# A change to a kernel

A Trainium2 kernel in raw Bass. Each change is traced through the code before it is run; then its result is given, and at the end why.

## The inputs

From the reference program:

~~~python
D_MODEL = 1024
BATCH = 1
SEQ = 256
DEPTH = 2
DEC_BATCH = 1
DEC_SEQ = 64
PAST_LEN = 512
CHUNK = 64
Q_BLOCK = 128
N_MIXERS = 2
N_DIFF_LAYERS = (DEPTH + 1) // 2
N_FOX_LAYERS = DEPTH // 2
DIFF_HEADS = 8
DIFF_HD = D_MODEL // (2 * DIFF_HEADS)
FOX_HEADS = 16
FOX_HD = D_MODEL // FOX_HEADS
N_GROUPS = 4
EXPERTS_PER_GROUP = 4
N_EXPERTS = N_GROUPS * EXPERTS_PER_GROUP
TOP_K_IN_GROUP = 2
D_EXPERT = 512
EPS = 1e-6
NEG_INF = -1e30
kernel_name = 'hybrid_diff_fox_hmoe_stream_step'
~~~

The reference program's inputs, by name, type and shape:

~~~text
x_prompt: float32 [1, 256, 1024]
x_sample: float32 [1, 64, 1024]
cache_diff_k: float32 [1, 1, 512, 8, 128]
cache_diff_v: float32 [1, 1, 512, 8, 128]
cache_fox_k: float32 [1, 1, 512, 16, 64]
cache_fox_v: float32 [1, 1, 512, 16, 64]
cache_fox_logf: float32 [1, 1, 512, 16]
norm_mix: float32 [2, 1024]
norm_ffn: float32 [2, 1024]
diff_w_in: float32 [1, 1024, 3072]
diff_w_out: float32 [1, 1024, 1024]
diff_q_norm: float32 [1, 64]
diff_k_norm: float32 [1, 64]
diff_lambda_q1: float32 [1, 64]
diff_lambda_k1: float32 [1, 64]
diff_lambda_q2: float32 [1, 64]
diff_lambda_k2: float32 [1, 64]
diff_subln: float32 [1, 128]
fox_w_in: float32 [1, 1024, 4112]
fox_b_f: float32 [1, 16]
fox_w_out: float32 [1, 1024, 1024]
fox_q_norm: float32 [1, 64]
fox_k_norm: float32 [1, 64]
moe_w_group: float32 [2, 1024, 4]
moe_b_group: float32 [2, 4]
moe_w_expert: float32 [2, 1024, 16]
moe_b_expert: float32 [2, 16]
moe_w_gate: float32 [2, 16, 1024, 512]
moe_w_up: float32 [2, 16, 1024, 512]
moe_w_down: float32 [2, 16, 512, 1024]
~~~

## The kernel

This version passes the check below. Parts that the changes do not touch are left out, as marked.

~~~python
from contextlib import ExitStack
import math
import numpy as np
import concourse.bass as bass
from concourse import mybir
F32 = mybir.dt.float32
F32R = mybir.dt.float32r
I32 = mybir.dt.int32
ALU = mybir.AluOpType
ACT = mybir.ActivationFunctionType
AX = mybir.AxisListType.X
P = 128
D = 1024
SEQ, DEC, PAST = 256, 64, 512
TILES = 3
TOK = TILES * P
KB = D // P
HD = 64
PAIRS = D // P
FOX_HEADS = 16
GROUPS, PER_GROUP, EXPERTS = 4, 4, 16
# ... lines 22 to 28 left out
PTILES = PAST // P
SMALL = 9
RAW, HI, EXTRA = 6, 4, 5
SLOTS = RAW + HI + EXTRA
# ... lines 33 to 37 left out
OUT_BLOCKS = D // F
MPAIRS = EXPERTS // 2
# ... lines 40 to 43 left out
C_ID, C_IOTA, C_TRI, C_BEFORE, C_AFTER, C_ONE = (i * P for i in range(6))
# ... lines 45 to 72 left out
def plan():
    tenant, uses = [0] * SLOTS, [0] * SLOTS
    count = [0, 0]
    ins, outs, moe = [], [], []
    def place(slot, end):
        U = Unit()
# ... lines 79 to 85 left out
    for l in range(2):
        units = []
        for q in range(2 * IN_BLOCKS[l] + 2 * OUT_BLOCKS):
            slot = q % RAW
            if l == 1 and q >= GATE_UNIT:
                slot = (q - GATE_UNIT) % 4
            U = place(slot, count[0] + 1)
            U.p = count[1]
            count[1] += 1
            U.hslot = q % HI
            U.hfree = tenant[RAW + U.hslot]
            tenant[RAW + U.hslot] = U.end
            units.append(U)
        ins.append(units[:2 * IN_BLOCKS[l]])
        outs.append(units[2 * IN_BLOCKS[l]:])
        attention = ins[l][-1].end
        begun = count[0]
        layer = []
        for c in range(6 * MPAIRS):
# ... lines 105 to 112 stand in the diff
            layer.append(couple)
        moe.append(layer)
    return ins, outs, moe
IN, OUT, MOE = plan()
def build(nc, A):
    with ExitStack() as ctx:
        S = lambda name: ctx.enter_context(nc.semaphore(name))
# ... lines 120 to 128 left out
        w_raw = sb("w_raw", [P, RAW, UNIT])
        w_lo = sb("w_lo", [P, RAW, UNIT], F32R, offset=ring_at)
# ... lines 131 to 135 left out
        w_hi = sb("w_hi", [P, HI, UNIT], F32R)
        w_more = sb("w_more", [P, HI, UNIT], F32, offset=hi_at)
        x = sb("x", [P, TILES, D])
        cst = sb("cst", [P, C_WIDTH])
        ident = cst[:, C_ID:C_ID + P]
        iota = cst[:, C_IOTA:C_IOTA + P]
        tri = cst[:, C_TRI:C_TRI + P]
        before = cst[:, C_BEFORE:C_BEFORE + P]
        after = cst[:, C_AFTER:C_AFTER + P]
# ... lines 145 to 149 left out
        gain = sb("gain", [P, 2, D])
# ... lines 151 to 161 left out
        pick_heads = sb("pick_heads", [FOX_HEADS, PAIRS, P], F32R)
        w_f = sb("w_f", [P, KB, FOX_HEADS])
        w_f_hi = sb("w_f_hi", [P, KB, FOX_HEADS], F32R)
        w_f_lo = sb("w_f_lo", [P, KB, FOX_HEADS], F32R)
        lf = sb("lf", [P, 7, TILES * FOX_HEADS])
        logf = sb("logf", [P, TILES, FOX_HEADS])
        logf_past = sb("logf_past", [P, PTILES, FOX_HEADS])
# ... lines 169 to 171 left out
        b_forget = sb("b_forget", [P, FOX_HEADS])
        ident_r = sb("ident_r", [P, FOX_HEADS], F32R)
# ... lines 174 to 190 left out
        h = sb("h", [P, TILES, D])
        o = sb("o", [P, TILES, D], offset=h_at)
        low_rows = sb("low_rows", [DEC, 2, F], offset=h_at + 8 * D)
# ... lines 194 to 198 left out
        f_rows = sb("f_rows", [FOX_HEADS, TOK], offset=kT_past_at)
        q_diag = sb("q_diag", [P, PAIRS, P])
        qT_at = at[0]
        qT = sb("qT", [P, PAIRS, SEQ])
        kT_new_at = at[0]
        kT_new = sb("kT_new", [P, PAIRS, SEQ + DEC])
        v_new_at = at[0]
        v_new = sb("v_new", [P, TILES, D])
        low_out = sb("low_out", [DEC, 2, F], offset=v_new_at + 8 * D)
        qk_at = at[0]
        qk = sb("qk", [P, 2, TILES, F])
        gate = sb("gate", [P, TILES, D], offset=qk_at)
# ... lines 211 to 213 left out
        off_hi = sb("off_hi", [FOX_HEADS, 832], F32R, offset=gain_at)
        off_lo = sb("off_lo", [FOX_HEADS, 832], F32R, offset=gain_at + 4 * D)
# ... lines 216 to 219 left out
        y_hi = sb("y_hi", [P, D], F32R, offset=region + 8 * D)
        x_slots = sb("x_slots", [P, D], offset=gain_at + 4 * D)
# ... lines 222 to 265 left out
        per_layer = dict(
            sq0=3, rstd0=3, h_ready0=3, tr0=6, hi0=6, lo0=6, proj_done=12, low_moved=6, low_added=6, qk_sq=12, qk_ms=12, qk_r=4, qk_n1=12,
            qk_normed=12, qk_tr=12, qk_evac=12, v_copied=6, g_acc=0, g_low=0, g_low_added=0, g_done=0, o_gated=0, k_stored=16 * 2 * TILES, v_stored=16 * TILES,
            k_loaded0=64, k_loaded1=64, v_loaded0=64, v_loaded1=64,
            q_zeroed=1, bias_ready=8, alibi=16, past_tr=8, past_ev=8, scores_done=24, max_done=24, neg_done=24, exp_done=24,
            mixed=24, dT_done=24, dT_copied=24, pv_done=24, o_done=24, o_zeroed=1, o_sqd=24, o_r=24, o_normed=24, o_tr=6,
# ... lines 272 to 275 left out
        L = {name: S(name) for name in per_layer}
# ... lines 277 to 279 left out
        fox = {name: S(f"fox_{name}") for name in ("wf_loaded", "lp_loaded", "wf_hi", "wf_lo", "f_done", "f_z", "f_exp",
                                                   "logf_ready", "logf_stored", "heads_ready", "off_done", "off_hi", "off_lo")}
        stores_done = S("stores_done")
        W_IN = [A["diff_w_in"][0], A["fox_w_in"][0]]
        W_OUT = [A["diff_w_out"][0], A["fox_w_out"][0]]
        K_CACHE = [A["cache_diff_k"].rearrange("a b s h d -> (a b s) (h d)"), A["cache_fox_k"].rearrange("a b s h d -> (a b s) (h d)")]
        V_CACHE = [A["cache_diff_v"].rearrange("a b s h d -> (a b s) (h d)"), A["cache_fox_v"].rearrange("a b s h d -> (a b s) (h d)")]
        K_OUT = [[A[n].rearrange("a b s h d -> (a b s) (h d)") for n in ("new_diff_k_prompt", "new_diff_k_sample")],
                 [A[n].rearrange("a b s h d -> (a b s) (h d)") for n in ("new_fox_k_prompt", "new_fox_k_sample")]]
        V_OUT = [[A[n].rearrange("a b s h d -> (a b s) (h d)") for n in ("new_diff_v_prompt", "new_diff_v_sample")],
                 [A[n].rearrange("a b s h d -> (a b s) (h d)") for n in ("new_fox_v_prompt", "new_fox_v_sample")]]
        x_p = A["x_prompt"][0]
        x_s = A["x_sample"][0]
        def token_rows(prompt, sample, t):
            return prompt[t * P:(t + 1) * P, :] if t < 2 else sample[0:DEC, :]
        def items():
            for j in range(3 * PAIRS):
# ... lines 297 to 322 left out
        def src_moe(l, e, kind, half):
            name = {"g": "moe_w_gate", "u": "moe_w_up", "d": "moe_w_down"}[kind]
            w = A[name][l]
# ... lines 326 to 332 left out
        def buffer(slot):
            if slot < RAW:
                return w_raw[:, slot, :]
            return w_more[:, slot - RAW, :] if slot < RAW + HI else w_extra[slot - RAW - HI][:, :]
        def couple(l, i, kind, half):
            return MOE[l][6 * i + 2 * "gud".index(kind) + half]
        def matrix_end(l, i, kind):
            return couple(l, i, kind, 1)[1].end
        OVER_SLOTS = [RAW + HI + i for i in range(EXTRA)] + [4]
        block = ctx.enter_context(nc.Block())
        @block.sync
        def _(sp):
            for t in range(TILES):
                sp.dma_start(x[0:ROWS[t], t, :], token_rows(x_p, x_s, t)).then_inc(x_loaded[t], 16)
            sp.dma_start(gain[:, 0, :], A["norm_mix"][0, :].partition_broadcast(P)).then_inc(gain_loaded[0][0], 16)
            sp.dma_start(ident, A["c_consts"][:, C_ID:C_ID + P]).then_inc(ident_loaded, 16)
# ... lines 349 to 353 left out
            def load_in(l, blocks):
                for b in blocks:
                    if l == 0 and b == 1:
                        sp.dma_start(cst[:, C_ID + P:], A["c_consts"][:, C_ID + P:]).then_inc(const_loaded, 16)
                    for half in range(2):
                        load_unit(IN[l][2 * b + half], src_proj(W_IN[l], b, half), F)
            def load_experts(l):
# ... lines 361 to 366 stand in the diff
                                    attention_over = True
                                    sp.wait_ge(L["pv_done"], BEFORE[l]["pv_done"] + 3 * PAIRS)
                                    sp.wait_ge(L["v_stored"], BEFORE[l]["v_stored"] + 16 * TILES)
                                load_unit(U, src_moe(l, 2 * i + j, kind, half))
            for l in range(2):
                load_in(l, range(2 * l, IN_BLOCKS[l]))
                for b in range(OUT_BLOCKS):
# ... lines 374 to 381 stand in the diff
                    sp.wait_ge(units_used, MOE[l][-1][1].end)
                    with sp.Fori(0, EXPERTS) as e:
                        for j, (kind, half) in enumerate([("g", 0), ("g", 1), ("u", 0), ("u", 1), ("d", 0), ("d", 1)]):
                            sp.wait_ge(OV[l]["over_used"], e * 18 + 13 + j)
                            sp.dma_start(buffer(OVER_SLOTS[j]), src_moe(l, e, kind, half)).then_inc(OV[l]["over_load"], 16)
                    sp.wait_ge(OV[l]["over_x"], EXPERTS * TILES)
            for t in range(TILES):
                sp.wait_ge(L["x_added"], 2 * 3 * MPAIRS - 3 + t + 1)
                sp.dma_start(token_rows(A["y_prompt"][0], A["y_sample"][0], t), x[0:ROWS[t], t, :]).then_inc(stores_done, 16)
            sp.wait_ge(stores_done, 16 * TILES)
        @block.gpsimd
        def _(pool):
# ... lines 394 to 396 left out
            qk_gains = [
                (qk_gain[:, 0, :], A["diff_q_norm"][0, :].partition_broadcast(P)),
                (qk_gain[:, 1, :], A["diff_k_norm"][0, :].partition_broadcast(P)),
                (qk_gain[:, 2, :], A["fox_q_norm"][0, :].partition_broadcast(P)),
                (qk_gain[:, 3, :], A["fox_k_norm"][0, :].partition_broadcast(P)),
            ]
            head_vectors = [
                (subln[:, :], A["diff_subln"][0, :].partition_broadcast(P)),
                (lamv[:, 0, :], A["diff_lambda_q1"][0, :].partition_broadcast(P)),
                (lamv[:, 1, :], A["diff_lambda_k1"][0, :].partition_broadcast(P)),
                (lamv[:, 2, :], A["diff_lambda_q2"][0, :].partition_broadcast(P)),
                (lamv[:, 3, :], A["diff_lambda_k2"][0, :].partition_broadcast(P)),
            ]
            small = [(b_forget[:, :], A["fox_b_f"][0, :].partition_broadcast(P))]
            for l in range(2):
                small += [
                    (w_router[:, l, :, 0:4], A["moe_w_group"][l].rearrange("(p k) n -> p k n", p=P)),
                    (w_router[:, l, :, 4:20], A["moe_w_expert"][l].rearrange("(p k) n -> p k n", p=P)),
                    (b_router[:, l, 0:4], A["moe_b_group"][l, :].partition_broadcast(P)),
                    (b_router[:, l, 4:20], A["moe_b_expert"][l, :].partition_broadcast(P)),
                ]
            assert len(small) == SMALL
            def rms(B, squares, done):
                for t in range(TILES):
                    ts = slice(t, t + 1)
                    pool.wait_ge(L[squares], B[squares] + t + 1)
                    link(pool, "pool", pool.tensor_scalar(mean[:, ts], ss[:, ts], 1.0 / D, EPS, ALU.mult, ALU.add))
                    pool.tensor_tensor(rstd[:, ts], mean[:, ts], neghalf[:, 0:1], ALU.pow).then_inc(L[done], 1)
            for l in range(2):
                B = BEFORE[l]
                if l == 0:
                    for dst, src in qk_gains:
# ... lines 429 to 437 stand in the diff
                        pool.wait_ge(L["past_tr"], B["past_tr"] + p - 1)
                    pool.dma_start(k_past[:, p % 2, :, :], K_CACHE[l][:, cols].rearrange("(i p) n -> p i n", p=P)).then_inc(L[f"k_loaded{p % 2}"], 16)
                def load_values(p):
                    cols = slice(p * P, (p + 1) * P)
                    if p >= 2:
                        pool.wait_ge(L["pv_done"], B["pv_done"] + 3 * (p - 2) + 3)
# ... lines 444 to 447 left out
                if l == 0:
                    for dst, src in head_vectors:
                        pool.dma_start(dst, src).then_inc(lam_loaded, 16)
                    pool.dma_start(dist[:, :], A["c_dist"]).then_inc(L["alibi"], 16)
                    pool.dma_start(gain[:, 1, :], A["norm_ffn"][0, :].partition_broadcast(P)).then_inc(gain_loaded[0][1], 16)
                    pool.wait_ge(L["h_ready0"], B["h_ready0"] + TILES)
                    pool.dma_start(gain[:, 0, :], A["norm_mix"][1, :].partition_broadcast(P)).then_inc(gain_loaded[1][0], 16)
# ... lines 455 to 470 left out
                if l == 1:
                    pool.wait_ge(fox["logf_ready"], 1)
                    for t in range(TILES):
                        prompt, sample = (A[n].rearrange("a b s h -> (a b s) h") for n in ("new_fox_logf_prompt", "new_fox_logf_sample"))
                        pool.dma_start(token_rows(prompt, sample, t), logf[0:ROWS[t], t, :]).then_inc(fox["logf_stored"], 16)
                    pool.wait_ge(units_used, IN[l][10].end)
                    pool.dma_start(mask[:, :], A["c_mask"]).then_inc(L["alibi"], 16)
# ... lines 478 to 480 left out
                def head_rms(c0, c1):
                    m, r = ms[0][:, c0:c1], rr[0][:, c0:c1]
                    k = (1.0 - LAMBDA_INIT) ** 2
                    pool.wait_ge(L["o_sqd"], B["o_sqd"] + c1)
# ... lines 485 to 488 left out
                for p in range(2, PAIRS):
                    if p + 2 < PAIRS:
                        load_keys(p + 2)
                    load_values(p)
                    if l == 0:
                        head_rms(3 * (p - 2), 3 * (p - 1))
                if l == 0:
# ... lines 496 to 501 stand in the diff
                rms(B, "sq1", "rstd1")
                pool.wait_ge(L["k_stored"], B["k_stored"] + 16 * 2 * TILES)
                pool.wait_ge(L["v_stored"], B["v_stored"] + 16 * TILES)
                if l == 1:
                    pool.wait_ge(fox["logf_stored"], 16 * TILES)
                pool.wait_ge(OV[l]["flag_ready"], 1)
# ... lines 508 to 511 left out
        def _(act):
            A_ = nc.scalar.activation
            def split_hi(U):
                act.wait_ge(raw_ready[U.slot], U.arrivals)
                if U.hfree:
                    act.wait_ge(units_used, U.hfree)
                A_(w_hi[:, U.hslot, :], w_raw[:, U.slot, :], ACT.Copy).then_inc(hi_ready, 1)
            for l in range(2):
                B = BEFORE[l]
                for t in range(TILES):
                    if l == 0:
                        act.wait_ge(x_loaded[t], 16)
# ... lines 524 to 545 stand in the diff
                        act.wait_ge(L["qk_tr"], B["qk_tr"] + i + 1)
                        bank = ps[:, 6 + i % 2, :].rearrange("p (k n) -> p k n", k=4)
                        pr = slice(4 * (b % 2), 4 * (b % 2) + 4)
                        if b < 2 and t < 2:
                            A_(qT[:, pr, t * P:(t + 1) * P], bank, ACT.Copy).then_inc(L["qk_evac"], 1)
                        elif b < 2:
                            act.wait_ge(L["q_zeroed"], B["q_zeroed"] + 1)
                            A_(q_diag[0:HD, pr, 0:DEC], bank[0:HD, :, 0:DEC], ACT.Copy)
                            A_(q_diag[HD:P, pr, DEC:P], bank[HD:P, :, 0:DEC], ACT.Copy).then_inc(L["qk_evac"], 1)
                        else:
                            n = ROWS[t]
                            A_(kT_new[:, pr, t * P:t * P + n], bank[:, :, 0:n], ACT.Copy).then_inc(L["qk_evac"], 1)
                def alibi(p):
                    if p >= 2:
                        act.wait_ge(L["max_done"], B["max_done"] + 3 * (p - 2) + 3)
                    A_(bias[:, p % 2, :], dist[:, :], ACT.Copy, scale=2.0 ** -(p + 1)).then_inc(L["bias_ready"], 1)
                proj = IN[l] + OUT[l]
                for b in range(QKV_BLOCKS):
                    kind = in_kind(b)
                    split_hi(proj[2 * b + 4])
                    if l == 1 and b == 0:
                        act.wait_ge(fox["f_done"], 1)
                        A_(f_rows[:, :], ps[0:FOX_HEADS, 7, 0:TOK], ACT.Copy).then_inc(fox["wf_hi"], 1)
                    for t in range(TILES):
                        wait_sum(act, B, "proj_done", IN[l], b, t)
                        n, src = ROWS[t], acc(b, t)
                        if t == 2:
                            if b == 0:
                                act.wait_ge(L["tr0"], B["tr0"] + 2 * TILES)
                            elif 2 <= b <= 5:
# ... lines 576 to 579 left out
                            A_(low_rows[:, b % 2, :], acc(b, t)[DEC:P, :], ACT.Copy).then_inc(L["low_moved"], 1)
                            if l == 1 and b == 1:
                                act.wait_ge(fox["off_done"], 1)
                                A_(off_hi[:, 0:320], ps[0:FOX_HEADS, 7, 0:320], ACT.Copy, scale=-1.0 / SCALE).then_inc(fox["off_hi"], 1)
                                A_(off_hi[:, 320:832], ps[0:FOX_HEADS, 6, 0:512], ACT.Copy, scale=1.0 / SCALE).then_inc(fox["off_hi"], 1)
# ... lines 585 to 588 left out
                        if kind in "qk":
# ... lines 590 to 592 left out
                        else:
                            A_(v_new[0:n, t, (b - 4) * F:(b - 3) * F], src[0:n, :], ACT.Copy).then_inc(L["v_copied"], 1)
                    if b < QKV_BLOCKS - 1:
                        split_hi(proj[2 * b + 5])
                    if l == 1 and b == 0:
                        act.wait_ge(fox["f_z"], 1)
                        A_(lf[:, 2, :], lf[:, 1, :], ACT.Exp, scale=-1.0).then_inc(fox["f_exp"], 1)
# ... lines 600 to 603 left out
                def gate_exp(j):
# ... lines 605 to 612 left out
                    else:
                        act.wait_ge(units_used, IN[1][GATE_UNIT + 2 * b + 1].end)
                        A_(gate[0:DEC, t, cols], ps[DEC:P, GATE_BANK, :], ACT.Copy).then_inc(L["g_low"], 1)
# ... lines 616 to 619 left out
                def square_head(j, p, t):
                    act.wait_ge(L["o_done"], B["o_done"] + j + 1)
                    if j >= 2:
                        act.wait_ge(L["o_sqd"], B["o_sqd"] + j - 1)
                    A_(o_sq[:, j % 2, :], o[:, t, p * P:(p + 1) * P], ACT.Square, accum_out=ms[0][:, j:j + 1]).then_inc(L["o_sqd"], 1)
                def past_keys(p):
                    act.wait_ge(L["past_tr"], B["past_tr"] + p + 1)
                    A_(kT_past[:, p % 2, :], ps[:, 5, :], ACT.Copy).then_inc(L["past_ev"], 1)
# ... lines 628 to 634 left out
                def copy_dT(j, p, t):
# ... lines 636 to 639 left out
                    if t < 2:
                        n = KEYS[t] * (1 if l == 0 else 2)
                        A_(dT[:, j % 2, 0:n], bank[:, 0:n], ACT.Copy).then_inc(L["dT_copied"], 1)
                    else:
                        A_(dT[:, j % 2, 0:4 * q], bank[:, 0:4 * q], ACT.Copy)
                        A_(dT[0:DEC, j % 2, 4 * q:5 * q], new_keys_T(j, l), ACT.Copy).then_inc(L["dT_copied"], 1)
# ... lines 646 to 648 left out
                if l == 0:
                    alibi(1)
                    for j, p, t in its:
                        if j + 1 < len(its):
                            exps(j + 1, its[j + 1][2])
                        if t == 1 and p + 1 < PAIRS:
# ... lines 655 to 657 left out
                        if t == 0 and 1 <= p < PAIRS - 1:
# ... lines 659 to 664 left out
                else:
                    for j, p, t in its:
                        if j + 1 < len(its):
                            exps(j + 1, its[j + 1][2])
                        if t == 1 and p + 1 < PAIRS:
# ... lines 670 to 672 left out
                        if j == 2:
                            split_hi(IN[1][GATE_UNIT + 3])
                        if j in (13, 16):
                            split_hi(OUT[1][(j - 13) // 3])
# ... lines 677 to 679 left out
                for i in range(2 * TILES):
# ... lines 681 to 683 left out
                    A_(dst, src, ACT.Copy).then_inc(L["o_hi"], 1)
                def move_out(b):
# ... lines 686 to 688 left out
                    A_(low_out[:, b, :], acc(b, 2)[DEC:P, :], ACT.Copy).then_inc(L["low_out_moved"], 1)
                if l == 1:
                    split_hi(OUT[l][2])
                split_hi(OUT[l][3])
                move_out(0)
                for t in range(TILES):
# ... lines 695 to 697 left out
                    if t == 0:
                        act.wait_ge(L["k_stored"], B["k_stored"] + 16 * 2 * TILES)
                        act.wait_ge(L["v_stored"], B["v_stored"] + 16 * TILES)
                        if l == 1:
                            act.wait_ge(fox["logf_stored"], 16 * TILES)
                    A_(h2[:, t, :], x[:, t, :], ACT.Square, accum_out=ss[:, t:t + 1]).then_inc(L["sq1"], 1)
                for t in range(TILES):
                    for half in range(2):
                        i = 2 * t + half
                        act.wait_ge(L["tr1"], B["tr1"] + i + 1)
                        A_(h2T[:, 4 * half:4 * half + 4, t * P:(t + 1) * P], ps[:, i, :].rearrange("p (k n) -> p k n", k=4), ACT.Copy).then_inc(L["ev1"], 1)
                for t in range(TILES):
                    A_(h2_hi[:, t, :], h2[:, t, :], ACT.Copy).then_inc(L["h2hi"], 1)
# ... lines 711 to 714 left out
                def copy_slots(i):
                    act.wait_ge(L["gathered"], B["gathered"] + 2 * i + 1)
                    A_(x_slots[:, 0:F], ps[:, 5, :], ACT.Copy).then_inc(L["slots_act"], 1)
                def slots_T(i):
                    act.wait_ge(L["slots_tr"], B["slots_tr"] + 2 * i + 1)
                    A_(xT[:, i % 2, 0:4, :].rearrange("p k n -> p (k n)"), ps[:, 5, :], ACT.Copy).then_inc(L["x_act"], 1)
                def copy_pickT(i):
                    act.wait_ge(L["pT_done"], B["pT_done"] + i + 1)
                    A_(pickT[:, i % 2, :, :].rearrange("p t n -> p (t n)"), ps[:, 7, 64:448], ACT.Copy).then_inc(L["pickT_ready"], 1)
                def outputs_hi(i):
                    for c in range(2):
# ... lines 726 to 729 left out
                        A_(y_hi[:, c * F:(c + 1) * F], ps[:, 3 + c, :], ACT.Copy).then_inc(L["y_hi"], 1)
# ... lines 731 to 733 left out
                for i in range(MPAIRS):
                    if i >= 1:
                        outputs_hi(i - 1)
                        act.wait_ge(L["hT_done"], B["hT_done"] + i)
                    act.wait_ge(units_used, matrix_end(l, i, "g"))
                    A_(hid[:, :], ps[:, 0, :], ACT.Silu).then_inc(L["silu_done"], 1)
# ... lines 740 to 747 stand in the diff
                act.wait_ge(OV[l]["flag_ready"], 1)
                flag_v = act.value_load(flag[0:1, 0:1])
                with act.If(flag_v > 0):
                    for i in range(2 * TILES):
                        t, half = divmod(i, 2)
                        act.wait_ge(OV[l]["over_tr"], i + 1)
                        A_(h2T[:, 4 * half:4 * half + 4, t * P:(t + 1) * P], ps[:, i, :].rearrange("p (k n) -> p k n", k=4), ACT.Copy).then_inc(OV[l]["over_act"], 1)
                    with act.Fori(0, EXPERTS) as e:
                        for t in range(TILES):
# ... lines 757 to 759 left out
                            A_(hidT[:, :, :].rearrange("p k n -> p (k n)"), ps[:, 2, :], ACT.Copy).then_inc(OV[l]["over_ht"], 1)
                            act.wait_ge(OV[l]["over_x"], e * TILES + t + 1)
        @block.tensor
        def _(pe):
# ... lines 764 to 768 left out
            def stay_busy(bank, n):
                for _ in range(n):
                    mm(ps[:, bank, 0:256], ident, cst[:, 0:256], start=True, stop=True)
# ... lines 772 to 777 left out
            def transposes(B, src, ready, done, counts=(1, 2, 3), tiles=range(TILES), spread=False):
                for i in range(2 * tiles[0], 2 * tiles[-1] + 2):
                    t, half = divmod(i, 2)
                    pe.wait_ge(L[ready], B[ready] + counts[t])
                    for k in range(4):
                        c = (4 * half + k) * P
                        block = every(src[:, t, :], 4 * half + k, KB) if spread else src[:, t, c:c + P]
                        ins = tr(ps[:, i, k * P:(k + 1) * P], block, ident)
                    ins.then_inc(L[done], 1)
            def project(B, units, b, a_hi, a_lo, low, done, free, last_transposes, between=None):
                for half in range(2):
                    U = units[2 * b + half]
# ... lines 790 to 811 left out
                        between()
            pe.wait_ge(ident_loaded, 16)
            for l in range(2):
                B = BEFORE[l]
                transposes(B, h, "h_ready0", "tr0", tiles=(0, 1))
                def last_in():
                    transposes(B, h, "h_ready0", "tr0", tiles=(2,))
                def forget_logits():
                    pe.wait_ge(fox["wf_lo"], 1)
                    out = ps[0:FOX_HEADS, 7, :]
                    for kb in range(KB):
                        mm(out[:, 0:TOK], w_f_hi[:, kb, :], hT_hi[:, kb, :], start=(kb == 0), stop=False)
                        mm(out[:, 0:2 * P], w_f_hi[:, kb, :], hT_lo[:, kb, 0:2 * P], start=False, stop=False)
                        ins = mm(out[:, 0:2 * P + DEC], w_f_lo[:, kb, :], hT_hi[:, kb, 0:2 * P + DEC], start=False, stop=(kb == KB - 1))
                    ins.then_inc(fox["f_done"], 1)
                def forget_rows_T():
                    pe.wait_ge(fox["wf_lo"], 2)
                    for t in range(TILES):
                        ins = tr(ps[:, 7, t * 16:(t + 1) * 16], f_rows[:, t * P:(t + 1) * P], ident[0:FOX_HEADS, 0:FOX_HEADS])
                    ins.then_inc(fox["f_done"], 1)
                def key_offsets():
                    pe.wait_ge(fox["logf_ready"], 1)
                    pe.wait_ge(fox["lp_loaded"], 16)
                    off = ps[0:FOX_HEADS, 7, :]
# ... lines 836 to 839 left out
                    for i in range(PTILES):
                        out = ps[0:FOX_HEADS, 6, i * P:(i + 1) * P]
                        ins = mm(out, logf_past[:, i, :], after, start=True, stop=(i == PTILES - 1))
                        for k in range(i + 1, PTILES):
                            ins = mm(out, logf_past[:, k, :], ones, start=False, stop=(k == PTILES - 1))
                    ins.then_inc(fox["off_done"], 1)
                def free_in(b, t):
                    if b >= 2 and t == 2:
                        pe.wait_ge(L["low_added"], B["low_added"] + b - 1)
                    elif b >= 2:
                        pe.wait_ge(L["qk_n1"], B["qk_n1"] + 3 * (b - 2) + t + 1)
                def transpose_qk(b):
                    for t in range(TILES):
# ... lines 853 to 856 left out
                        elif l == 1:
                            pe.wait_ge(fox["off_lo"], 2)
                        n = ROWS[t]
                        for k in range(4):
                            ins = tr(ps[:, 6 + i % 2, k * P:k * P + n], qk[0:n, b % 2, t, k * P:(k + 1) * P], ident[0:n, 0:n])
                        ins.then_inc(L["qk_tr"], 1)
                for b in range(QKV_BLOCKS):
                    project(B, IN[l], b, hT_hi, hT_lo, "lo0", "proj_done", free_in, last_in, forget_logits if l == 1 and b == 0 else None)
# ... lines 865 to 872 left out
                def past_keys(p):
# ... lines 874 to 880 left out
                    for i in range(PTILES):
                        ins = tr(ps[:, 5, i * P:(i + 1) * P], k_past[:, p % 2, i, :], ident)
                    ins.then_inc(L["past_tr"], 1)
                def offsets(out, head, n, width, a, stop=True):
                    if width == P:
                        sel = ident_r[0:FOX_HEADS, head:head + 1].to_broadcast([FOX_HEADS, P])
                    else:
                        sel = pick_heads[:, head // 2, :]
# ... lines 889 to 912 left out
                def probs_T(j, p, t):
# ... lines 914 to 920 left out
                    if t < 2:
                        for i in range(KEYS[t] // P * (1 if l == 0 else 2)):
                            ins = tr(bank[:, i * P:(i + 1) * P], pr[:, i * P:(i + 1) * P], ident)
                    elif l == 0:
# ... lines 925 to 927 left out
                    else:
                        pe.wait_ge(L["past_ev"], B["past_ev"] + min(p + 2, PAIRS))
                        for kb in range(PTILES):
                            tr(bank[:, kb * P:(kb + 1) * P], pr[:, kb * P:(kb + 1) * P], ident)
# ... lines 932 to 963 left out
                if l == 1:
                    pe.wait_ge(fox["heads_ready"], 1)
# ... lines 966 to 972 left out
                def gate_part(j, part):
# ... lines 974 to 977 left out
                    for kb in rows[:1] if part == 0 else rows[1:]:
                        U = IN[1][GATE_UNIT + 2 * b + kb // 4]
# ... lines 980 to 1061 left out
                def slots(i):
# ... lines 1063 to 1084 left out
                def down(i):
                    pe.wait_ge(L["hT_copied"], B["hT_copied"] + i + 1)
                    for half in range(2):
# ... lines 1088 to 1090 left out
                        for n in range(4):
                            c, k = (n % 2, n // 2) if half == 0 else (n // 2, n % 2)
                            fb = 2 * half + k
                            for j, U in enumerate(pair):
                                ins = mm(ps[j * CAP:(j + 1) * CAP, 3 + c, :], hidT[:, fb, j * CAP:(j + 1) * CAP],
                                         buffer(U.slot)[:, k * D + c * F:k * D + (c + 1) * F], start=(fb == 0), stop=(fb == 3))
                                if n == 3:
                                    ins.then_inc(units_used, 1)
                                elif half == 1 and n == 1:
                                    ins.then_inc(L["y0_done"], 1)
                def back(i, tiles):
                    for t in tiles:
# ... lines 1103 to 1111 left out
                slots(0)
                for i in range(MPAIRS):
# ... lines 1114 to 1120 left out
                    if i + 1 < MPAIRS:
# ... lines 1122 to 1129 left out
                    if i + 1 < MPAIRS:
                        transpose_slots(i + 1)
                    pe.wait_ge(L["hid_done"], B["hid_done"] + i + 1)
                    for k in range(4):
                        ins = tr(ps[:, 2, k * P:(k + 1) * P], every(hid[:, :], k, 4), ident)
                    ins.then_inc(L["hT_done"], 1)
                    if i >= 1:
                        back(i - 1, (1,))
                        if i + 1 < MPAIRS:
# ... lines 1139 to 1141 left out
                    if i + 1 < MPAIRS:
                        slots(i + 1)
# ... lines 1144 to 1146 left out
                pe.wait_ge(L["pickT_ready"], B["pickT_ready"] + MPAIRS)
                back(MPAIRS - 1, range(TILES))
                pe.wait_ge(OV[l]["flag_ready"], 1)
                flag_v = pe.value_load(flag[0:1, 0:1])
                with pe.If(flag_v > 0):
                    for i in range(2 * TILES):
                        t, half = divmod(i, 2)
                        pe.wait_ge(OV[l]["over_done"], t + 1)
                        for k in range(4):
                            ins = tr(ps[:, i, k * P:(k + 1) * P], every(h2[:, t, :], 4 * half + k, KB), ident)
# ... lines 1157 to 1159 left out
                    with pe.Fori(0, EXPERTS) as e:
                        pe.wait_ge(OV[l]["over_load"], e * 96 + 96)
                        for t in range(TILES):
# ... lines 1163 to 1170 left out
                            for k in range(4):
                                ins = tr(ps[:, 2, k * P:(k + 1) * P], every(hid[:, :], k, 4), ident)
                            ins.then_inc(OV[l]["over_tr"], 1)
                            pe.wait_ge(OV[l]["over_ht"], e * TILES + t + 1)
                            for j in range(2):
                                for k in range(2):
                                    fb = 2 * j + k
                                    for c in range(2):
                                        ins = mm(ps[:, 3 + c, :], hidT[:, fb, :], buffer(OVER_SLOTS[4 + j])[:, k * D + c * F:k * D + (c + 1) * F],
# ... lines 1180 to 1183 left out
        def _(dve):
            v = nc.vector
            def split_lo(U):
                dve.wait_ge(hi_ready, U.p + 1)
                v.tensor_tensor(w_lo[:, U.slot, :], w_raw[:, U.slot, :], w_hi[:, U.hslot, :].bitcast(F32), ALU.subtract).then_inc(lo_ready, 1)
            def norm(B, rstd_name, which, l, dst, done, tiles=range(TILES)):
                for t in tiles:
                    dve.wait_ge(L[rstd_name], B[rstd_name] + t + 1)
                    v.scalar_tensor_tensor(dst[:, t, :], x[:, t, :], rstd[:, t:t + 1], gain[:, which, :], ALU.mult, ALU.mult).then_inc(L[done], 1)
            v.memset(x[DEC:P, 2, :], 0.0).then_inc(x_padded, 1)
# ... lines 1194 to 1217 stand in the diff
                    z3 = z.rearrange("p (t h) -> p t h", t=3)
                    link(dve, "dve", v.tensor_tensor(z3, ps[:, 7, 0:48].rearrange("p (t h) -> p t h", t=3),
                                                     b_forget[:, :].unsqueeze(1).to_broadcast([P, 3, 16]), ALU.add))
                    link(dve, "dve", v.tensor_scalar(m0, z, -1.0, None, ALU.mult))
                    v.tensor_tensor(az, z, m0, ALU.max).then_inc(fox["f_z"], 1)
                    dve.wait_ge(fox["f_exp"], 1)
# ... lines 1224 to 1233 left out
                    v.scalar_tensor_tensor(logf[:, :, :].rearrange("p t h -> p (t h)"), q, -2.0, m0, ALU.mult, ALU.add).then_inc(fox["logf_ready"], 1)
                def offsets_lo():
                    dve.wait_ge(fox["off_hi"], 1)
                    v.scalar_tensor_tensor(off_lo[:, 0:320], ps[0:FOX_HEADS, 7, 0:320], -1.0 / SCALE, off_hi[:, 0:320].bitcast(F32),
                                           ALU.mult, ALU.subtract).then_inc(fox["off_lo"], 1)
                    dve.wait_ge(fox["off_hi"], 2)
                    v.scalar_tensor_tensor(off_lo[:, 320:832], ps[0:FOX_HEADS, 6, 0:512], 1.0 / SCALE, off_hi[:, 320:832].bitcast(F32),
                                           ALU.mult, ALU.subtract).then_inc(fox["off_lo"], 1)
# ... lines 1242 to 1245 left out
                proj = IN[l] + OUT[l]
                for b in range(QKV_BLOCKS):
                    kind = in_kind(b)
                    split_lo(proj[2 * b + 4])
                    if l == 1 and b == 0:
                        dve.wait_ge(fox["wf_hi"], 2)
                        low = f_rows[:, 2 * P:2 * P + DEC]
                        v.tensor_tensor(low, low, f_rows[:, 2 * P + DEC:3 * P], ALU.add).then_inc(fox["wf_lo"], 1)
                    if kind == "v":
                        add_low(b)
                        if b < QKV_BLOCKS - 1:
                            split_lo(proj[2 * b + 5])
# ... lines 1258 to 1260 left out
                    if kind in "qk":
# ... lines 1262 to 1269 left out
                        split_lo(proj[2 * b + 5])
                        dve.wait_ge(L["qk_r"], B["qk_r"] + b + 1)
                        for t in range(TILES):
                            n = ROWS[t]
                            src = acc(b, t) if t < 2 else low_rows[:, b % 2, :]
                            v.tensor_tensor(qk[0:n, b % 2, t, :].rearrange("p (n d) -> p n d", d=HD), src[0:n, :].rearrange("p (n d) -> p n d", d=HD),
                                            rr[b % 2][0:n, 8 * t:8 * t + 8].unsqueeze(2).to_broadcast([n, 8, HD]), ALU.mult).then_inc(L["qk_n1"], 1)
                        for t in range(TILES):
# ... lines 1278 to 1280 left out
                            gn = qk_gain[0:n, 2 * l + b // 2, :].unsqueeze(1).to_broadcast([n, 8, HD])
# ... lines 1282 to 1284 left out
                    if l == 0 and b == 4:
# ... lines 1286 to 1290 left out
                        link(dve, "dve", v.tensor_tensor(lamw[:, 4:5], lamw[:, 3:4], lamw[:, 2:3], ALU.subtract))
# ... lines 1292 to 1296 left out
                        link(dve, "dve", v.tensor_tensor(ident2[:, :], ident[:, 0:HD], ident[:, HD:P], ALU.add))
                        link(dve, "dve", v.tensor_copy(ident_r[:, :], ident[:, 0:FOX_HEADS]))
                its = list(items())
                probs = [probs_0, probs_1][l]
                def row_max(j, p, t):
                    dve.wait_ge(L["scores_done"], B["scores_done"] + j + 1)
                    if l == 0:
                        dve.wait_ge(L["bias_ready"], B["bias_ready"] + p + 1)
# ... lines 1305 to 1354 left out
                def norm_head(j, p, t):
                    dve.wait_ge(L["o_r"], B["o_r"] + j + 1)
                    vw = o[:, t, p * P:(p + 1) * P]
                    v.scalar_tensor_tensor(vw, vw, rr[0][:, j:j + 1], subln[:, :], ALU.mult, ALU.mult).then_inc(L["o_normed"], 1)
# ... lines 1359 to 1367 left out
                def gate_o(b, t):
                    g = gate[0:ROWS[t], t, b * F:(b + 1) * F]
                    vw = o[0:ROWS[t], t, b * F:(b + 1) * F]
                    dve.wait_ge(L["o_done"], B["o_done"] + (3 * PAIRS // 2) * (b + 1) - 2 + t)
# ... lines 1372 to 1405 left out
                for i in range(2 * TILES):
# ... lines 1407 to 1409 left out
                    v.tensor_tensor(lo_part(oT_hi, oT_lo, i), src, hi.bitcast(F32), ALU.subtract).then_inc(L["o_lo"], 1)
# ... lines 1411 to 1420 left out
                if l == 1:
                    split_lo(OUT[l][2])
                split_lo(OUT[l][3])
# ... lines 1424 to 1430 left out
                norm(B, "rstd1", 1, l, h2, "h_ready1", tiles=(0,))
                add_out(1, 2)
                norm(B, "rstd1", 1, l, h2, "h_ready1", tiles=(1, 2))
                def low_parts(t):
                    dve.wait_ge(L["h2hi"], B["h2hi"] + t + 1)
                    v.tensor_tensor(h2_lo[:, t, :], h2[:, t, :], h2_hi[:, t, :].bitcast(F32), ALU.subtract).then_inc(L["h2lo"], 1)
# ... lines 1437 to 1439 left out
                wide = lambda ap, n: ap.unsqueeze(2).to_broadcast([P, 3, n])
                def first_of(dst, vals, top_, scratch, best, n):
                    K(v.tensor_tensor(scratch, vals, wide(top_, n), ALU.is_equal))
                    K(v.tensor_tensor(scratch, scratch, prio[:, EXPERTS - n:EXPERTS].unsqueeze(1).to_broadcast([P, 3, n]), ALU.mult))
# ... lines 1444 to 1446 left out
                K(v.tensor_tensor(lg, ps[:, 6, 0:60].rearrange("p (t n) -> p t n", t=3), b_router[:, l, :].unsqueeze(1).to_broadcast([P, 3, 20]), ALU.add))
                gl = lg[:, :, 0:4]
                K(v.tensor_reduce(gmx, gl, AX, ALU.max))
                v.tensor_tensor(gd, gl, wide(gmx, 4), ALU.subtract).then_inc(L["logit_sb"], 1)
                first_of(oh, gl, gmx, t4, top1, 4)
                K(v.tensor_scalar(pen, oh, -1.0, 1e30, ALU.add, ALU.mult))
                K(v.tensor_tensor(me.rearrange("p t (g e) -> p t g e", g=4), lg[:, :, 4:20].rearrange("p t (g e) -> p t g e", g=4),
                                  pen.unsqueeze(3).to_broadcast([P, 3, 4, 4]), ALU.add))
# ... lines 1455 to 1461 left out
                v.tensor_tensor(dv, v2, v1, ALU.subtract).then_inc(L["logit_sb"], 1)
                low_parts(2)
                def build_pick(g):
                    if g >= 1:
                        dve.wait_ge(L["pT_done"], B["pT_done"] + 2 * g)
                    at_ = pos[:, :, PER_GROUP * g:PER_GROUP * (g + 1)].unsqueeze(3).to_broadcast([P, TILES, PER_GROUP, CAP])
                    slot = iota[:, 0:CAP].unsqueeze(1).unsqueeze(1).to_broadcast([P, TILES, PER_GROUP, CAP])
# ... lines 1469 to 1488 left out
                v.tensor_tensor(gates_hl[:, :, EXPERTS:2 * EXPERTS], gate16, gates_hl[:, :, 0:EXPERTS].bitcast(F32), ALU.subtract).then_inc(L["routed"], 1)
                def copy_slots(i):
                    dve.wait_ge(L["gathered"], B["gathered"] + 2 * i + 2)
                    v.tensor_copy(x_slots[:, F:D], ps[:, 6, :]).then_inc(L["slots_dve"], 1)
# ... lines 1493 to 1502 left out
                def outputs_lo(i):
                    for c in range(2):
                        dve.wait_ge(L["y_hi"], B["y_hi"] + 2 * i + c + 1)
                        cs = slice(c * F, (c + 1) * F)
                        v.tensor_tensor(y_lo[:, cs], ps[:, 3 + c, :], y_hi[:, cs].bitcast(F32), ALU.subtract).then_inc(L["y_lo"], 1)
                def add_back(i, tiles):
                    for t in tiles:
# ... lines 1510 to 1512 left out
                slots_T(0)
                take_gates(0)
                for i in range(MPAIRS):
                    if i >= 1:
                        outputs_lo(i - 1)
                    if i % 2 == 1 and i + 1 < MPAIRS:
# ... lines 1519 to 1524 stand in the diff
                    v.scalar_tensor_tensor(hid[:, :], hid[:, :], slot_gate[:, i % 2:i % 2 + 1], ps[:, 1, :], ALU.mult, ALU.mult).then_inc(L["hid_done"], 1)
                    if i >= 1:
                        add_back(i - 1, (0,))
                    if i + 1 < MPAIRS:
                        slots_T(i + 1)
                    if i >= 1:
# ... lines 1531 to 1536 stand in the diff
                flag_v = dve.value_load(flag[0:1, 0:1])
                kept = chain["dve"]
                with dve.If(flag_v > 0):
                    for t in range(TILES):
                        v.tensor_tensor(h2[:, t, :], h2_hi[:, t, :].bitcast(F32), h2_lo[:, t, :].bitcast(F32), ALU.add).then_inc(OV[l]["over_done"], 1)
# ... lines 1542 to 1558 left out
_OUT_SHAPES = [
    ("y_prompt", (1, SEQ, D)), ("y_sample", (1, DEC, D)),
# ... lines 1561 to 1567 left out
def kernel(**inputs):
# ... lines 1569 to 1574 left out
    for name, a in host.items():
        arrays[f"in_{name}"] = a
        aps[name] = nc.dram_tensor(f"in_{name}", a.shape, mybir.dt.from_np(a.dtype), kind="ExternalInput").ap()
    for name, shape in _OUT_SHAPES:
        aps[name] = nc.dram_tensor(f"out_{name}", shape, F32, kind="ExternalOutput").ap()
# ... lines 1580 to 1582 left out
~~~

## The check

Each version is built for the chip and then run in the instruction-level simulator with its race detector on. The run must end, and the outputs must be finite and agree with the reference within bounds. A version can fail by a data race, a semaphore race, a deadlock, NaN or inf, wrong values, a read of memory that it has not written, or a refusal by the build. The simulator fills memory that was never written with NaN and refuses most reads of bytes that still belong to an earlier tile.

## Change 1, to the kernel above

~~~diff
--- before.py
+++ after.py
@@ -105,8 +105,8 @@
             couple = []
             end = count[0] + 2
             for j in range(2):
-                late = l == 0 and 2 * c + j >= 12 * MPAIRS - 12
-                slots = [s for s in range(SLOTS) if not late or s in (4, 5) or s >= RAW + 2]
+                left = 12 * MPAIRS - (2 * c + j) if l == 0 else 12 * MPAIRS
+                slots = [s for s in range(SLOTS) if not (left <= 28 and s < 4 or left <= 16 and RAW <= s < RAW + HI)]
                 lent = lambda s: s >= RAW + HI or (l == 1 and s in (4, 5))
                 since = lambda s: attention + 0.5 if lent(s) and tenant[s] <= begun else tenant[s]
                 couple.append(place(min(slots, key=lambda s: (since(s), s)), end))
@@ -361,6 +361,8 @@
                 attention_over = False
                 for i in range(MPAIRS):
                     for kind in "gud":
+                        if l == 0 and i == MPAIRS - 2 and kind == "d":
+                            load_in(1, range(2))
                         for half in range(2):
                             for j, U in enumerate(couple(l, i, kind, half)):
                                 if (U.slot >= RAW + HI or (l == 1 and U.slot in (4, 5))) and not attention_over:
@@ -374,8 +376,6 @@
                     for half in range(2):
                         load_unit(OUT[l][2 * b + half], src_proj(W_OUT[l], b, half), F)
                 load_experts(l)
-                if l == 0:
-                    load_in(1, range(2))
                 sp.wait_ge(OV[l]["flag_ready"], 1)
                 flag_v = sp.value_load(flag[0:1, 0:1])
                 with sp.If(flag_v > 0):
@@ -429,9 +429,6 @@
                         pool.dma_start(dst, src).then_inc(qk_gains_loaded, 16)
                 rms(B, "sq0", "rstd0")
                 pool.memset(q_diag[:, :, :], 0.0).then_inc(L["q_zeroed"], 1)
-                if l == 1:
-                    pool.dma_start(w_f[:, :, :], W_IN[1][:, 4 * D:4 * D + FOX_HEADS].rearrange("(k p) n -> p k n", p=P)).then_inc(fox["wf_loaded"], 16)
-                    pool.dma_start(logf_past[:, :, :], A["cache_fox_logf"].rearrange("a b (i p) h -> p (a b i) h", p=P)).then_inc(fox["lp_loaded"], 16)
                 def load_keys(p):
                     cols = slice(p * P, (p + 1) * P)
                     if p >= 2:
@@ -496,6 +493,11 @@
                     head_rms(3 * (PAIRS - 2), 3 * (PAIRS - 1))
                     for i in range(3 * (PAIRS - 1), 3 * PAIRS):
                         head_rms(i, i + 1)
+                    pool.wait_ge(L["o_normed"], 3 * PAIRS)
+                    pool.wait_ge(L["bias_ready"], PAIRS)
+                    pool.wait_ge(L["o_sqd"], 3 * PAIRS)
+                    pool.dma_start(w_f[:, :, :], W_IN[1][:, 4 * D:4 * D + FOX_HEADS].rearrange("(k p) n -> p k n", p=P)).then_inc(fox["wf_loaded"], 16)
+                    pool.dma_start(logf_past[:, :, :], A["cache_fox_logf"].rearrange("a b (i p) h -> p (a b i) h", p=P)).then_inc(fox["lp_loaded"], 16)
                 else:
                     pool.wait_ge(L["scores_done"], B["scores_done"] + 3 * PAIRS)
                     pool.dma_start(gain[:, 1, :], A["norm_ffn"][1, :].partition_broadcast(P)).then_inc(gain_loaded[1][1], 16)
@@ -524,22 +526,18 @@
                         if t == 2:
                             act.wait_ge(x_padded, 1)
                     else:
-                        if t == 0:
-                            split_hi(IN[1][0])
                         act.wait_ge(L["x_added"], 3 * MPAIRS - 3 + t + 1)
                     A_(h[:, t, :], x[:, t, :], ACT.Square, accum_out=ss[:, t:t + 1]).then_inc(L["sq0"], 1)
                 for i in range(2 * TILES):
-                    if i == 4 or (l == 0 and i == 2):
+                    if l == 0 and i in (2, 4):
                         split_hi(IN[l][i // 2 - 1])
                     t, half = divmod(i, 2)
                     act.wait_ge(L["tr0"], B["tr0"] + i + 1)
                     dst, src = hi_part(hT_hi, i)
                     A_(dst, src, ACT.Copy).then_inc(L["hi0"], 1)
-                split_hi(IN[l][2])
-                split_hi(IN[l][3])
-                if l == 1:
-                    act.wait_ge(fox["wf_loaded"], 16)
-                    A_(w_f_hi[:, :, :], w_f[:, :, :], ACT.Copy).then_inc(fox["wf_hi"], 1)
+                if l == 0:
+                    split_hi(IN[l][2])
+                    split_hi(IN[l][3])
                 def evacuate_qk(b):
                     for t in range(TILES):
                         i = 3 * b + t
@@ -740,8 +738,17 @@
                     if i + 1 < MPAIRS:
                         copy_slots(i + 1)
                         slots_T(i + 1)
+                    elif l == 0:
+                        split_hi(IN[1][0])
+                        split_hi(IN[1][1])
                     act.wait_ge(L["hT_done"], B["hT_done"] + i + 1)
                     A_(hidT[:, :, :].rearrange("p k n -> p (k n)"), ps[:, 2, :], ACT.Copy).then_inc(L["hT_copied"], 1)
+                    if l == 0 and i == MPAIRS - 2:
+                        act.wait_ge(fox["wf_loaded"], 16)
+                        A_(w_f_hi[:, :, :], w_f[:, :, :], ACT.Copy).then_inc(fox["wf_hi"], 1)
+                    if l == 0 and i == MPAIRS - 1:
+                        split_hi(IN[1][2])
+                        split_hi(IN[1][3])
                     if i + 1 < MPAIRS:
                         copy_pickT(i + 1)
                 outputs_hi(MPAIRS - 1)
@@ -1194,24 +1201,17 @@
             for l in range(2):
                 B = BEFORE[l]
                 dve.wait_ge(gain_loaded[l][0], 16)
-                norm(B, "rstd0", 0, l, h, "h_ready0", tiles=(0,))
-                if l == 1:
-                    split_lo(IN[1][0])
-                norm(B, "rstd0", 0, l, h, "h_ready0", tiles=(1, 2))
+                norm(B, "rstd0", 0, l, h, "h_ready0")
                 for i in range(2 * TILES):
-                    if i == 4 or (l == 0 and i == 2):
+                    if l == 0 and i in (2, 4):
                         split_lo(IN[l][i // 2 - 1])
                     t, half = divmod(i, 2)
                     dve.wait_ge(L["hi0"], B["hi0"] + i + 1)
                     hi, src = hi_part(hT_hi, i)
                     v.tensor_tensor(lo_part(hT_hi, hT_lo, i), src, hi.bitcast(F32), ALU.subtract).then_inc(L["lo0"], 1)
-                split_lo(IN[l][2])
-                split_lo(IN[l][3])
-                if l == 1:
-                    v.tensor_copy(pick_heads[:, :, :].rearrange("h p (c n) -> h (p c) n", c=2),
-                                  ident[0:FOX_HEADS, 0:FOX_HEADS].unsqueeze(2).to_broadcast([FOX_HEADS, FOX_HEADS, DEC])).then_inc(fox["heads_ready"], 1)
-                    dve.wait_ge(fox["wf_hi"], 1)
-                    v.tensor_tensor(w_f_lo[:, :, :], w_f[:, :, :], w_f_hi[:, :, :].bitcast(F32), ALU.subtract).then_inc(fox["wf_lo"], 1)
+                if l == 0:
+                    split_lo(IN[l][2])
+                    split_lo(IN[l][3])
                 def forget_gates():
                     dve.wait_ge(fox["f_done"], 2)
                     z, az, e, s, s2, q, m0 = (lf[:, i, :] for i in range(7))
@@ -1519,6 +1519,14 @@
                         build_pick((i + 1) // 2)
                     if i + 1 < MPAIRS:
                         copy_slots(i + 1)
+                    if l == 0 and i == MPAIRS - 2:
+                        v.tensor_copy(pick_heads[:, :, :].rearrange("h p (c n) -> h (p c) n", c=2),
+                                      ident[0:FOX_HEADS, 0:FOX_HEADS].unsqueeze(2).to_broadcast([FOX_HEADS, FOX_HEADS, DEC])).then_inc(fox["heads_ready"], 1)
+                    if l == 0 and i == MPAIRS - 1:
+                        dve.wait_ge(fox["wf_hi"], 1)
+                        v.tensor_tensor(w_f_lo[:, :, :], w_f[:, :, :], w_f_hi[:, :, :].bitcast(F32), ALU.subtract).then_inc(fox["wf_lo"], 1)
+                        split_lo(IN[1][0])
+                        split_lo(IN[1][1])
                     dve.wait_ge(units_used, matrix_end(l, i, "u"))
                     dve.wait_ge(L["silu_done"], B["silu_done"] + i + 1)
                     dve.wait_ge(L["slot_gated"], B["slot_gated"] + i + 1)
@@ -1531,6 +1539,9 @@
                         add_back(i - 1, (1, 2))
                     if i + 1 < MPAIRS:
                         take_gates(i + 1)
+                if l == 0:
+                    split_lo(IN[1][2])
+                    split_lo(IN[1][3])
                 outputs_lo(MPAIRS - 1)
                 add_back(MPAIRS - 1, range(TILES))
                 dve.wait_ge(OV[l]["flag_ready"], 1)
~~~

### Trace

1. The hunks, in order.
- `plan()`: for layer 0, slots 0 to 3 are barred when `left <= 28`, and slots RAW to RAW+3 (6 to 9) when `left <= 16`. Layer 1 always has `left` = 96.
- SP: `load_in(1, range(2))` moves from after `load_experts(0)` to before pair 6's "d" loads.
- Pool: the `w_f` and `logf_past` DMAs leave the start of layer 1 for the end of layer 0's attention, behind waits on `o_normed`, `bias_ready` and `o_sqd`.
- ACT: the splits of `IN[1][0..3]` and the `w_f_hi` copy leave the head of layer 1.
- ACT, MoE loop: the same instructions reappear at pairs 6 and 7.
- DVE: the matching `split_lo`, `pick_heads` and `w_f_lo` leave the head of layer 1.
- DVE, MoE loop: they reappear at pairs 6 and 7 and after the loop.

2. Plan arithmetic. MPAIRS = 8, so there are 48 couples and 96 units in layer 0. Pair i owns couples 6i to 6i+5, in the order g, u, d. `left <= 28` means 2c+j >= 68, so c >= 34, which is pair 5's "d". `left <= 16` means c >= 40, which is pair 6's "d". Both thresholds fall on a couple's first unit, so no couple is divided. The last 16 units choose among slots 4, 5 and 10 to 14, seven slots. A couple needs two, so a slot is always available once earlier units end. Layer 1 keeps all slots, as the old `late` false did.

3. Do the per-slot arrivals still follow the queue order on SP? `IN[1][0..3]` have q = 0..3, so `slot = q % RAW` gives 0 to 3. The plan places them after all of `MOE[0]`. SP now issues them before pair 6's "d" and pair 7's loads, but those 16 units use none of slots 0 to 3. Pair 5's "d" and pair 6's "g" and "u" avoid slots 0 to 3 too and are issued earlier. Every slot therefore sees its loads in plan order, and the tenants of slots 0 to 3 end no later than pair 5's "u". The loads need no later work to free their slots.

4. The hi buffers. `w_more` shares `hi_at` with `w_hi`. `U.hfree = tenant[RAW + U.hslot]` for hslots 0 to 3 is at most the end of pair 6's "u" (left 17). ACT at pair 7 has already passed `units_used >= matrix_end(l, 7, "g")`, which is larger. `split_hi` also waits `U.hfree` itself. No pair 6 "d" or pair 7 load writes slots 6 to 9, so nothing overwrites the early hi halves. This closes on the plan's second bar.

5. The split counters. `split_lo` waits `hi_ready >= U.p + 1`, a count over all splits. ACT issues `IN[1]` 0, 1, then 2, 3, after every `OUT[0]` split. Layer 1 then begins at `proj[2 * b + 4]`, index 4. The removed layer 1 copies covered 0 (at t == 0), 1 (at i == 4), 2 and 3, so each unit is split once. `l == 0 and i in (2, 4)` keeps units 0 and 1 of layer 0. DVE follows the same order.

6. Can the engines wait on each other at pair 7? ACT runs `outputs_hi(6)`, Silu(7), hi 0 and 1, then waits `hT_done`. DVE runs `outputs_lo(6)`, waits `wf_hi >= 1`, runs lo 0 and 1, then makes `hid`. PE's `hT_done` for pair 7 needs `hid`. The hi splits need only SP's loads and `hfree`, both met by step 3 and step 4, and Silu's inputs were gathered at pair 6. ACT therefore reaches hi 0 and 1 without that `hid`, and DVE is released. After `hidT`, ACT does hi 2 and 3, then `outputs_hi(7)`. DVE does lo 2 and 3 after the loop, before `outputs_lo(7)`, which waits `y_hi` after those splits. There is no cycle.

7. The chain of `w_f`. Pool waits `o_normed` 24, `bias_ready` 8 and `o_sqd` 24. `per_layer` gives 24 for the first and third, and 8 for `bias_ready`; these are layer 0's full totals. The work producing them is attention, which needs nothing Pool issues later. Pool goes on to `rms(B, "sq1", "rstd1")` without waiting for the DMAs. ACT at pair 6 waits `wf_loaded >= 16` and increments `wf_hi` to 1. Only the `f_rows` copy takes it to 2, after `f_done`, which PE gives after `wf_lo >= 1`, which DVE gives after its `wf_hi >= 1`. The counts cannot be met by the wrong increment. `lp_loaded` and `heads_ready` are still incremented once, before PE's waits.

8. Do the early writes land on memory still in use? The declarations of `w_f`, `logf_past`, `pick_heads`, `w_f_hi` and `w_f_lo` show no offset, and the lines around them are left out. The three new waits match the last readers or writers of `subln` (`norm_head`), `dist` (`alibi`) and `o_sq` (`square_head`). `bias`, read by DVE's `row_max`, is covered too, because the last `o_normed` follows each head's maximum through the exponentials, `o_done` and `o_r`. The ACT and DVE writes come at pair 6, and ACT has waited on `wf_loaded`, so they follow attention. An overlap with a buffer of the out projection, router or experts cannot be seen in the printed lines, and none shown gives one. `mask` arrives in layer 1 only after `units_used >= IN[1][10].end`, past the forget logits.

9. The overflow branch. `OVER_SLOTS` is slots 10 to 14 and slot 4. The early units occupy raw slots 0 to 3 and `w_hi`. IN[1][4], in slot 4, is still loaded by `load_in(l, range(2 * l, ...))` after the branch. No conflict arises. `w_lo` has `RAW` slots at `ring_at`, whose definition is left out. It is indexed by `U.slot`, so only positions 0 to 3 are written early. If it overlays `w_raw`, as its shape suggests, those are the units' own bytes.

10. Operands and engines. All moved instructions keep their operands and engines; only their place changes. The Trainium skill's DMA page says the full increment of 16 shows that the data has landed, and both new waits use 16 on dedicated semaphores. `w_f_lo` reads `w_f` on DVE, reached through ACT's `wf_hi`, which follows `wf_loaded`. The `split_lo` read of `w_raw` follows ACT's `raw_ready` wait through `hi_ready`. Nothing is read before it is written.

11. Weighing. The riskiest new access is ACT writing `w_hi` while layer 0's experts still use borrowed slots; `act.wait_ge(units_used, U.hfree)` with the bar on slots 6 to 9 closes it. The residual doubt is the unseen placement of the fox weights, where the three waits look matched to the overlaid buffers. No printed line leads to a failure, so the forecast is a pass.

Verdict before the run: it passes the check (chance of passing: 77 in 100).

### Result

The version failed with a data race.

~~~text
RaceCondition: Single-core race (core 0)
READ(hT_hi_81) without proper synchronization with prior op WRITE(hT_hi_81) which is Activation instruction #268, but this READ is only synchronized with Activation instructions through #267.
Prior Instruction I-1629 : ACT Activation wait:S[tr0]>=12 out=[dt.float32r@hT_hi_81_set+1792:[[3072, 128], [384, 4], [1, 64]]] in=[dt.float32@ps_set+2560:[[4096, 128], [128, 4], [1, 64]], 0, 1, 0] func=ActivationFunctionType.Copy  update:S[hi0]++1
Current Instruction I-4516 :  PE Matmult out=[dt.float32@ps_set+3584:[[4096, 16], [1, 384]]] in=[dt.float32r@hT_hi_81_set+1536:[[3072, 128], [1, 384]], dt.float32r@w_f_hi_70_set+64:[[128, 128], [1, 16]]] start_tensor_calc=False stop_tensor_calc=False tile_size=(128, 32) tile_position=(0, 0) 
~~~

## Trying a fix

The message sets the ACT copy of `hi0` for `i == 5` (`wait:S[tr0]>=12`, `hT_hi` at +1792 = 4*384 + 256, #268) against PE's read at +1536 = 4*384, `kb == 4` in `forget_logits`; PE is ordered only through #267. Before the change ACT made `w_f_hi` after all six `hi0` copies, and DVE made `w_f_lo` after all six `lo0` writes, so `wf_lo >= 1` also proved layer 1's `hT_hi` and `hT_lo` complete. Moving the `w_f_hi` and `w_f_lo` code into layer 0's pairs 6 and 7 removed that proof. A repair must order `forget_logits` after this layer's last `lo0`. DVE waits for `hi0` before each `lo0`, so one wait covers both writers, and the early weight preparation stays.

~~~diff
--- before.py
+++ after.py
@@ -826,4 +826,5 @@
                 def forget_logits():
                     pe.wait_ge(fox["wf_lo"], 1)
+                    pe.wait_ge(L["lo0"], B["lo0"] + 2 * TILES)
                     out = ps[0:FOX_HEADS, 7, :]
                     for kb in range(KB):
~~~

`B["lo0"]` is 6 in layer 1, so the wait asks for 12, the total of both layers, reached only after `hi0` reaches 12. It cannot be stricter than the old order, where `wf_lo` followed all these writes in DVE's program, so PE must already have issued the last transposes and no deadlock is added. The remaining risk is another ordering that the moved instructions used to supply in left-out lines, or a buffer overlap met only later in layer 1. Chance of passing: 86 in 100.

The patched version passed the check.

The pass confirms that the `lo0` wait cures the race; the patched version was not run on a chip. All of the change is kept. Placed at the head of `forget_logits`, the wait also holds kb 0 to 3, which do not need half 1's last piece, but `wf_lo` held them as long before the change. It could perhaps stand before kb 4 instead; that was not tried, and it would leave kb 0 to 3 to the waits in `project`, whose lines are left out. No other printed place needs the same wait.

## Why change 1 failed

The rule that decides the case, from the code and the message: a wait orders only what precedes its increment. Before the change the increment of `wf_lo` stood behind DVE's loop over `hi0` and `lo0`, and that place protected the reads in `forget_logits`. The Trainium skill's architecture page says engines run in parallel and that unsynced access to the same memory is a real hazard, so a chip is exposed too (not run).

The trace in hindsight. Step 7 stopped short. It followed `wf_lo` as a count: "The counts cannot be met by the wrong increment". That is true, but the step assumed that a count which still matches still orders the same things, and never asked what else PE had learned from that wait. The printed `forget_logits` reads `hT_hi[:, kb, :]` and `hT_lo`, and in the failing version has no other wait of its own. Whether the waits of `project`, which calls it as `between`, cover those reads lies in left-out lines; the message shows that they reach only ACT #267. Step 10 then closed with "Nothing is read before it is written" after checking only the operands of the moved instructions, not the consumer of the moved increment.

Step 8 is loose as well: it puts the DVE writes at pair 6, but `w_f_lo` is written at pair 7, and `pick_heads` is not ordered by ACT's wait on `wf_loaded`. Step 10's "both new waits use 16" is wrong too: the three waits the change adds are on `o_normed`, `bias_ready` and `o_sqd`, with 24, 8 and 24, and the wait of 16 on `wf_loaded` was only moved. Step 11's "No printed line leads to a failure" falls as well: the lost ordering can be read from the printed `forget_logits` and the diff, although only the message shows that nothing in the left-out lines replaces it. The sums of step 2 recount correctly, and the patched version's pass shows no second fault behind the first.

To carry over. When an increment is moved earlier, go to each wait on it and list every buffer read or written behind that wait. Each access that was safe only because earlier work on its buffer preceded the increment's old place needs another ordering; one wait may serve several, as the wait on `lo0` does here.
